# A change to a kernel

A Trainium2 kernel in raw Bass. Each change is traced through the code before it is run; then its result is given, and at the end why.

## The inputs

From the reference program:

~~~python
D_MODEL = 1024
BATCH = 1
SEQ = 2048
DEPTH = 1
MLA_HEADS = 8
MLA_Q_RANK = 256
MLA_KV_RANK = 128
MLA_NOPE_DIM = 64
MLA_ROPE_DIM = 32
MLA_QK_DIM = MLA_NOPE_DIM + MLA_ROPE_DIM
MLA_V_DIM = 64
MLA_WIDTH = MLA_HEADS * MLA_V_DIM
DSA_HEADS = 8
DSA_KV_HEADS = 2
DSA_HEAD_DIM = 64
DSA_WIDTH = DSA_HEADS * DSA_HEAD_DIM
DSA_ROT_DIM = DSA_HEAD_DIM // 4
IDX_HEADS = 8
IDX_DIM = 32
IDX_ROT_DIM = IDX_DIM // 4
INDEX_TOPK_MAX = 256
ROPE_THETA = 500000.0
Q_BLOCK = 128
NORM_EPS = 1e-6
IN_SPLITS = (
    MLA_Q_RANK, MLA_KV_RANK, MLA_ROPE_DIM, MLA_WIDTH,
    DSA_HEADS * DSA_HEAD_DIM, DSA_KV_HEADS * DSA_HEAD_DIM,
    DSA_KV_HEADS * DSA_HEAD_DIM, DSA_WIDTH,
    IDX_HEADS * IDX_DIM, IDX_DIM, IDX_HEADS,
    D_MODEL, D_MODEL,
)
D_IN = sum(IN_SPLITS)
N_MIXERS = 4
EPS = 1e-6
NEG = -1e30
BIG = 1e30
T5_BUCKETS = 32
T5_MAX_DIST = 128
ATTN_HEADS = 16
HEAD_DIM = D_MODEL // ATTN_HEADS
KV_HEADS = 4
GQA = ATTN_HEADS // KV_HEADS
SWA_WINDOW = 128
RWKV_HEAD = 64
def setup_inputs(seed=0):
    out = dict(first_inputs(seed))
    for name, value in second_inputs(seed + 1).items():
        if name != "x":
            out[name + "_2"] = value
    return out
def setup_inputs(seed=0):
    import zlib
    import numpy as np
    out = dict(_drawn_inputs(seed))
    spreads = {}
    factors = {'norm_gain': 8.0,
     'b_merge': 8.0,
     'mla_q_norm': 8.0,
     'mla_kv_norm': 8.0,
     'mla_q_gain': 8.0,
     'mla_k_gain': 8.0,
     'dsa_q_gain': 8.0,
     'dsa_k_gain': 8.0,
     'norm_g_2': 5.798,
     'a_sinks_2': 64.0}
    for name, (base, spread) in spreads.items():
        noise = np.random.default_rng([zlib.crc32(name.encode()), seed]).standard_normal(out[name].shape)
        drawn = base * np.exp(spread * noise) if base else spread * noise
        out[name] = __import__('jax').numpy.asarray(drawn.astype(out[name].dtype))
    for name, factor in factors.items():
        out[name] = (out[name] * factor).astype(out[name].dtype)
    return out
~~~

## The kernel

This version passes the check below. Parts that the changes do not touch are left out, as marked.

~~~python
import math
from contextlib import ExitStack
import numpy as np
import concourse.bass as bass
from concourse import mybir
from concourse.alu_op_type import AluOpType as ALU
F32 = mybir.dt.float32
F32R = mybir.dt.float32r
BF16 = mybir.dt.bfloat16
I32 = mybir.dt.int32
ACT = mybir.ActivationFunctionType
AX = mybir.AxisListType
P = 128
T = 2048
NT = T // P
D = 1024
KD = D // P
GT = 512
NG = T // GT
EPS = 1e-6
H = 8
QK, NOPE, ROPE_M = 96, 64, 32
HD = 64
KV = 2
IDX = 32
# ... lines 26 to 32 left out
WH, WKV, WG = 16, 4, 4
# ... lines 34 to 36 left out
class Sems:
    def __init__(self, nc):
        self.nc, self.live = nc, []
    def __call__(self, name, count=None):
        if count is None:
            self.live.append(self.nc.alloc_semaphore(name=name))
            return self.live[-1]
        return [self(f"{name}{i}") for i in range(count)]
    def end_stage(self):
# ... lines 46 to 51 stand in the diff
    return pe.matmul(out, l[0], r[0], start=False, stop=stop)
FREQS = [(ROPE_M, 0), (ROT_D, ROPE_M // 2), (ROT_I, ROPE_M // 2 + ROT_D // 2)]
# ... lines 54 to 62 left out
PARTS = [(A_COLS, 416 + IDX + H), (C_COLS, GT), (B_COLS, GT)]
# ... lines 64 to 81 left out
def stage_front(nc, sem, ident, a, h_dram, qkT, qbT, kbT, qiT, kiT, va, vb, wi, bias):
    n_slots = 12 * (NT + 2)
    uses = [("X", 0, 0), ("X", 0, 1)] + [front_turn(n) for n in range(n_slots) if front_turn(n) is not None]
    ring = {use: r for r, use in enumerate(uses)}
    place = lambda t, b: 6 * t + BLOCKS.index(b)
    S = 4
    stores_of = lambda z: 96 if BLOCKS[z % 6] == 5 else 32
    stored_until = lambda z: sum(stores_of(y) for y in range(z % S, z, S))
    with ExitStack() as c:
        sb = lambda n, s, d=F32: c.enter_context(nc.sbuf_tensor(f"b_{n}", s, d))
        wh = [sb(f"wh{x}", [P, KD, w], F32R) for x, (_, w) in enumerate(PARTS)]
        wl = [sb(f"wl{x}", [P, KD, w], F32R) for x, (_, w) in enumerate(PARTS)]
        uqs = [sb(f"uq_{n}", [P, 2, H * QK], F32R) for n in ("hi", "lo")]
        ukvs = [sb(f"ukv_{n}", [P, D], F32R) for n in ("hi", "lo")]
        xt = sb("xt", [P, 2, D])
# ... lines 97 to 102 left out
        ch = sb("ch", [P, 3, P], F32R)
# ... lines 104 to 115 left out
        gain = sb("gain", [P, KD])
# ... lines 117 to 119 left out
        ss, ms, sd, rs = (sb(n, [P, NT]) for n in ("ss", "ms", "sd", "rs"))
# ... lines 121 to 129 left out
        raw = [qk[:].rearrange("p a n -> p (a n)")[:, x * D:(x + 1) * D] for x in range(3)] + [
            sq[:, x * D:(x + 1) * D] for x in range(2)]
        slots = len(raw)
        n_w = 3 * KD // 2
        n_raw = n_w + 3
        const_in, gain_in, pos_in, freq_made, w_hi, w_lo, trig_r, trig, ident_made = (
            sem(f"b_{n}") for n in ("const_in", "gain_in", "pos_in", "freq_made", "w_hi", "w_lo", "trig_r", "trig",
                                    "ident_made"))
        bias.start(sem, c, p_u[0:WH, 2, 0:3 * P])
        w_in = sem("b_w_in", n_raw)
        x_in, h_stored = sem("b_x_in", 2), sem("b_h_stored", 2)
# ... lines 141 to 152 left out
        rows = lambda t: slice(t * P, (t + 1) * P)
# ... lines 154 to 159 left out
        def is_turned(eng, use):
            eng.wait_ge(turned, ring[use] + 1)
        def raw_of(x, k):
            return raw[(x * KD + k) // 2 % slots][:, k % 2 * GT:k % 2 * GT + PARTS[x][1]]
# ... lines 164 to 175 left out
            def load_x(t):
                if t >= 2:
                    is_turned(sp, ("X", t - 2, 1))
                sp.dma_start(xt[:, t % 2], a["x"][0][rows(t), :]).then_inc(x_in[t % 2], 16)
# ... lines 180 to 701 left out
    packed = True
# ... lines 703 to 718 left out
    steps, late = [], []
# ... lines 720 to 758 left out
    R, S = layer.depth, layer.split_ring
# ... lines 760 to 764 left out
    ring = lambda n, place: (n_b[n] + n + place) % B
    n_sub = lambda n, s: 4 * n + s
    with ExitStack() as c:
        sb = lambda n, s, d=F32: c.enter_context(nc.sbuf_tensor(f"{tag}_{n}", s, d))
# ... lines 769 to 776 left out
        spread = sb("spread", [P, 2, GT])
# ... lines 778 to 783 left out
        scored, moved, shifted, exped, turned, hi_done, lo_done, multiplied, inverted, inv_turned, spread_done, weighed, out_done = (
            sem(f"{tag}_{n}") for n in ("scored", "moved", "shifted", "exped", "turned", "hi_done",
                                        "lo_done", "multiplied", "inverted", "inv_turned", "spread_done",
                                        "weighed", "out_done"))
        stored, lowered = sem(f"{tag}_stored", 2), sem(f"{tag}_lowered")
        n_s = [sum(-(-k // GT) for u in units[:n] for k in u["keys"]) for n in range(len(units) + 1)]
        output_read = weighed if layer.packed else out_done
        layer.setup(nc, sem, ident, c, dict(exped=exped, inverted=inverted, multiplied=multiplied, moved=moved,
                                            lo_done=lo_done, n_b=n_b, n_s=n_s))
# ... lines 793 to 987 left out
    scale = QK ** -0.5
    def __init__(self, qkT, va, oT, bias_job):
        self.qkT, self.va, self.oT, self.bias_job = qkT, va, oT, bias_job
        self.of = [(h, NG - 1 - g if h % 2 else g) for h in range(H) for g in range(NG)]
        self.units = [dict(keys=[P * (NG * g + s + 1) for s in range(4)],
                           blocks=[(j, max(0, j - 4 * g)) for j in range(4 * g + 4)])
                      for _, g in self.of]
    def setup(self, nc, sem, ident, ctx, sems):
        sb = lambda n, s, d=F32: ctx.enter_context(nc.sbuf_tensor(f"mla_{n}", s, d))
# ... lines 997 to 1032 left out
        for half in range(2):
# ... lines 1034 to 1073 left out
    steps, given = [("W", 0), ("W", 1)], 0
# ... lines 1075 to 1086 left out
        before, after = tiles[n - 1] if n else None, tiles[n - 2] if n >= 2 else None
# ... lines 1088 to 1112 left out
        sb = lambda n, s, d=F32: c.enter_context(nc.sbuf_tensor(f"i_{n}", s, d))
        hT = [sb(f"hT_{n}", [P, NT, KD, P], F32R) for n in ("hi", "lo")]
        ws = sb("ws", [P, KD, P])
        wh = sb("wh", [P, 2, KD, P], F32R)
        wl = sb("wl", [P, 2, KD, P], F32R)
# ... lines 1118 to 1125 left out
        bias = sb("bias", [P, T], BF16)
# ... lines 1127 to 1147 left out
        k_in, stored, bias_in, w_loaded, w_hi, w_split, filled, evacuated = (
            sem(f"i_{n}") for n in ("k_in", "stored", "bias_in", "w_loaded", "w_hi", "w_split", "filled",
                                    "evacuated"))
        q_in, h_in, g_stored = sem("i_q_in", 2), sem("i_h_in", NG), sem("i_g_stored", 2)
        consts, scored, relued, summed, masked, started, signed, stepped, counted, turned, made, fixed = (
            sem(f"i_{n}") for n in ("consts", "scored", "relued", "summed", "masked", "started", "signed",
                                    "stepped", "counted", "turned", "made", "fixed"))
# ... lines 1155 to 1415 left out
class Dsa(Attention):
    scale = HD ** -0.5
    def __init__(self, qbT, kbT, vb, mask, oT):
        self.qbT, self.kbT, self.vb, self.mask, self.oT = qbT, kbT, vb, mask, oT
        self.units = [dict(keys=[P * (t + 1)] * 4, blocks=[(j, 0) for j in range(t + 1)])
                      for t in range(NT) for g in range(KV)]
    def setup(self, nc, sem, ident, ctx, sems):
        sb = lambda n, s, d=F32: ctx.enter_context(nc.sbuf_tensor(f"dsa_{n}", s, d))
        self.nc, self.sems = nc, sems
        self.q = sb("q", [P, 2, H, P], F32R)
        self.k_hi = sb("k_hi", [P, KV, T], F32R)
# ... lines 1427 to 1437 left out
        at = slice(t * P, (t + 1) * P)
        for half in range(2):
# ... lines 1440 to 1448 left out
        at, blocks = slice(group * GT, (group + 1) * GT), slice(4 * group, 4 * group + 4)
# ... lines 1450 to 1468 left out
    def bias(self, n, s, k0, w):
# ... lines 1470 to 1472 left out
    def store(self, n):
        t, g = n // KV, n % KV
        rows = self.oT[g * 4 * HD:(g + 1) * 4 * HD, t * P:(t + 1) * P]
# ... lines 1476 to 1486 left out
class BiasJob:
    pieces = 4
    def __init__(self, nc, ctx, one_hot, table, spread):
        self.nc, self.one_hot, self.table, self.spread = nc, one_hot, table, spread
        self.row = ctx.enter_context(nc.sbuf_tensor("t_row", [WH, 3 * P], F32))
    def start(self, sem, ctx, ps):
        sb = lambda n, s: ctx.enter_context(self.nc.sbuf_tensor(f"t_{n}", s, F32))
        self.hot, self.tab = sb("hot", [32, 3 * P]), sb("tab", [32, WH])
        self.ps = ps
        self.loaded, self.product, self.filled = (sem(f"t_{n}") for n in ("loaded", "product", "filled"))
# ... lines 1497 to 1512 left out
        self.stored = sem("t_stored")
# ... lines 1514 to 1521 left out
CHUNKS = 3
# ... lines 1523 to 1532 left out
def band_block(n):
    m, d = divmod(n, 3)
    u = m - 6
    if d == 0 or not 0 <= u < UNITS or (u < WKV and d == 1):
        return None
# ... lines 1538 to 1544 stand in the diff
        if band_block(n) is not None:
            uses.append(("B",) + band_block(n))
# ... lines 1547 to 1559 stand in the diff
        kh = sb("kh", [P, WKV, 3, P], F32R)
        kl = sb("kl", [P, WKV, 3, P], F32R)
        v = sb("v", [P, 4, WKV, P], F32R)
        probs = sb("probs", [P, 3, 4, 2 * P])
        th = sb("th", [P, 3, 4, P], F32R)
# ... lines 1565 to 1572 stand in the diff
        inv = sb("inv", [P, 3, 4])
        p_p = c.enter_context(nc.psum_tensor("win_p_p", [P, 2, GT], F32))
# ... lines 1575 to 1595 stand in the diff
            eng.wait_ge(released[ring[use] % 3], ring[use] // 3 + 1)
        def is_turned(eng, use):
            eng.wait_ge(turned, ring[use] + 1)
        @block.sync
        def _(sp):
# ... lines 1601 to 1620 stand in the diff
                    load_x(t)
                u = m - 2 * WKV
                if u >= 0:
                    t, g = divmod(u, WKV)
# ... lines 1625 to 1630 stand in the diff
        def _(pool):
            flat = spread.rearrange("h r u -> h (r u)")[:, P - 1:P - 1 + P * (3 * P - 1)]
            toeplitz = flat.rearrange("h (q u) -> q h u", u=3 * P - 1)[:, :, 0:2 * P]
            pool.dma_start(b[:], toeplitz).then_inc(bias_in, 16)
# ... lines 1635 to 1680 left out
        def _(pe):
# ... lines 1682 to 1698 left out
            def project(t, ch, part):
                use = CHUNKS * t + ch
                if part == 0:
                    if ch == 0:
                        free(pe, ("X", t, 0))
                        free(pe, ("X", t, 1))
# ... lines 1705 to 1714 stand in the diff
                t, g = divmod(u, WKV)
# ... lines 1716 to 1770 left out
        def _(act):
# ... lines 1772 to 1829 left out
            def lower_half(u):
# ... lines 1831 to 1833 left out
                nc.scalar.activation(lower[0:HD, u % 2], p_o[HD:P], ACT.Copy).then_inc(lowered, 1)
# ... lines 1835 to 1845 stand in the diff
                    use = n // 4 - 1
                    evacuate(use // CHUNKS, use % CHUNKS)
# ... lines 1848 to 1851 left out
                for use in band_turns(n):
# ... lines 1853 to 1858 stand in the diff
                use = CHUNKS * t + ch
                p = p_p[:, use % 2]
                if ch == 0:
                    dve.wait_ge(v_hi, t + 1)
# ... lines 1863 to 1892 left out
            def largest(u):
# ... lines 1894 to 1898 left out
                for x in range(4):
                    dve.wait_ge(scored, 2 * u + x // 2 + 1)
                    nc.vector.tensor_tensor_reduce(
                        out=probs[:, u % 3, x, k0:], in0=p_s[:, x // 2, x % 2, k0:], in1=b[:, 4 * g + x, k0:],
                        scale=1.0, scalar=sink8[:, 4 * g + x:4 * g + x + 1], op0=ALU.add, op1=ALU.max,
# ... lines 1904 to 1915 left out
            def join(u):
                dve.wait_ge(lowered, u + 1)
                if u >= 2:
                    dve.wait_ge(stored[u % 2], 16 * (u // 2))
                nc.vector.tensor_tensor(ot[0:HD, u % 2], p_o[0:HD], lower[0:HD, u % 2], ALU.add).then_inc(out_done, 1)
            for use in (("X", 0, 0), ("X", 0, 1)):
                turn(use)
# ... lines 1923 to 1934 stand in the diff
                    split_probs(*band_block(n - 1))
# ... lines 1936 to 1943 left out
                if d == 0 and 0 <= m - 7 < UNITS:
# ... lines 1945 to 1965 stand in the diff
        x = sb("x", [P, 2, D])
        junk = sb("junk", [P, D])
        ss, ms, sd = (sb(n, [P, NT]) for n in ("ss", "ms", "sd"))
# ... lines 1969 to 1974 stand in the diff
            sem(f"m_{n}") for n in ("w_hi", "w_lo", "gated", "o_hi", "o_lo", "branched", "weighed", "summed", "a_hi",
                                    "a_lo", "filled", "added", "squared", "meaned", "rooted"))
        block = c.enter_context(nc.Block())
        rows = lambda t: slice(t * P, (t + 1) * P)
# ... lines 1979 to 1984 stand in the diff
            return wh[:, n - KD], wl[:, n - KD]
        @block.sync
        def _(sp):
# ... lines 1988 to 2007 left out
            def load_x(t):
                if t >= 2:
                    sp.wait_ge(stored[t % 2], 16 * (t // 2))
                    sp.wait_ge(squared, t - 1)
                sp.dma_start(x[:, t % 2], residual[rows(t), :]).then_inc(x_in[t % 2], 16)
# ... lines 2013 to 2018 stand in the diff
            for n in range(1, KD):
# ... lines 2020 to 2023 left out
            for n in range(KD, 2 * KD):
# ... lines 2025 to 2030 stand in the diff
            for g in range(2, n_groups + 1):
                for n in range(4 * g, min(4 * g + 4, 4 * n_groups)):
# ... lines 2033 to 2041 stand in the diff
                sp.wait_ge(stored[p], 16 * (NT // 2))
# ... lines 2043 to 2078 left out
        def _(act):
# ... lines 2080 to 2095 left out
            def square(t):
                act.wait_ge(added, t + 1)
                if t >= 1:
                    act.wait_ge(squared, t)
                else:
                    act.wait_ge(w_lo, 2 * KD)
# ... lines 2102 to 2107 stand in the diff
                round_weights(n)
            round_a(0)
            round_o(1)
            for n in range(KD, 2 * KD):
                round_weights(n)
# ... lines 2113 to 2121 stand in the diff
            for n in range(2 * n_groups):
                pool.wait_ge(o_hi, n + 1)
                nc.gpsimd.tensor_tensor(ol[:, n % 2], o[:, n % 2], oh[:, n % 2].bitcast(F32),
                                        ALU.subtract).then_inc(o_lo, 1)
        @block.vector
        def _(dve):
# ... lines 2128 to 2151 left out
            def add(t):
                dve.wait_ge(x_in[t % 2], 16 * (t // 2 + 1))
                dve.wait_ge(filled, t + 1)
                nc.vector.tensor_tensor(x[:, t % 2], p_y[:, t % 2].rearrange("p a b -> p (a b)"), x[:, t % 2],
                                        ALU.add).then_inc(added, 1)
            def mean(t):
                dve.wait_ge(squared, t + 1)
                nc.vector.tensor_scalar(ms[:, t:t + 1], ss[:, t:t + 1], 1.0 / D, EPS, ALU.mult,
                                        ALU.add).then_inc(meaned, 1)
# ... lines 2161 to 2166 stand in the diff
                split_weights(n)
# ... lines 2168 to 2174 left out
            for g in range(1, n_groups + 1):
                if g >= 2 and g < n_groups:
                    for f in range(KD):
# ... lines 2178 to 2236 stand in the diff
                sp.dma_start(x[:, t % 2], x1[rows(t), :]).then_inc(r_in[t % 2], 16)
# ... lines 2238 to 2262 stand in the diff
            load_r(0)
# ... lines 2264 to 2274 left out
        def _(pe):
            def open_group(g):
                pe.wait_ge(h_in[g % 2], 32 * (g // 2 + 1))
                for b in range(BANKS):
# ... lines 2279 to 2286 stand in the diff
                    last.then_inc(z_made, 1)
            def multiply(t):
                g, s = t // 2, slice(t % 2 * P, (t % 2 + 1) * P)
                if t >= 2:
                    pe.wait_ge(added, t - 1)
# ... lines 2292 to 2308 left out
        def _(act):
# ... lines 2310 to 2316 left out
            def round_a(g):
                if g >= 1:
                    act.wait_ge(filled, 2 * g)
                for b in range(BANKS):
                    act.wait_ge(gated, BANKS * g + b + 1)
                    nc.scalar.activation(ah[:, 2 * b:2 * b + 2], a[:, 2 * b:2 * b + 2], ACT.Copy).then_inc(a_hi, 1)
            def square(t):
                act.wait_ge(added, t + 1)
                if t >= 1:
                    act.wait_ge(squared, t)
# ... lines 2327 to 2344 stand in the diff
                square(2 * g - 1)
                round_a(g)
                if g + 1 < n_groups:
# ... lines 2348 to 2360 left out
        def _(dve):
# ... lines 2362 to 2366 left out
            def add(t):
# ... lines 2368 to 2372 left out
                nc.vector.tensor_scalar(ms[:, t:t + 1], ss[:, t:t + 1], 1.0 / D, EPS, ALU.mult,
                                        ALU.add).then_inc(meaned, 1)
            def finish(t):
                dve.wait_ge(rooted, t + 1)
                nc.vector.reciprocal(fs[:, t:t + 1], sd[:, t:t + 1])
# ... lines 2378 to 2398 stand in the diff
                    finish(t)
# ... lines 2400 to 2403 left out
def program(nc, a, out):
    with ExitStack() as c:
        sem = Sems(nc)
        dram = lambda n, *s, d=F32: nc.dram_tensor(f"scratch_{n}", s, d).ap()
        gates = dram("gates", 3072, T)
# ... lines 2409 to 2413 left out
        oaT, obT = dram("oaT", H * HD, T), dram("obT", H * HD, T)
        x1 = dram("x1", T, D)
        h2T, o2T = dram("h2T", 2, P, KD, T), dram("o2T", WH * HD, T)
        spread = dram("spread", WH, P, 3 * P)
        ident = c.enter_context(nc.sbuf_tensor("ident", [P, P], F32))
        rs = c.enter_context(nc.sbuf_tensor("rs_2", [P, NT], F32))
        with ExitStack() as c1:
            bias = BiasJob(nc, c1, a["one_hot"], a["t5_table_2"], spread)
            stage_front(nc, sem, ident, a, h_dram, qkT, qbT, kbT, qiT, kiT, va, vb, wi, bias)
            sem.end_stage()
            stage_attention(nc, sem, "mla", ident, Mla(qkT, va, oaT, bias))
            sem.end_stage()
        stage_index(nc, sem, ident, qiT, kiT, wi, mask, h_dram, a["w_in"][0],
                    a["b_merge"][0].rearrange("a n -> (a n)"), gates)
# ... lines 2428 to 2440 stand in the diff
    w = given["w_in"][0]
    packed = np.zeros((3, KD, P, GT), w.dtype)
    for part, (columns, _) in enumerate(PARTS):
# ... lines 2444 to 2450 stand in the diff
    w = np.stack([w_mla, w_dsa]).reshape(2, 4, P, KD, P)
    return np.ascontiguousarray(w.transpose(3, 2, 0, 1, 4).reshape(KD, P, D))
_INS = ["x", "positions", "norm_gain", "w_in", "b_merge", "mla_q_norm", "mla_w_uq", "mla_kv_norm",
# ... lines 2454 to 2456 left out
def kernel(**inputs):
# ... lines 2458 to 2460 left out
    given = {name: np.ascontiguousarray(inputs[name]) for name in _INS}
# ... lines 2462 to 2472 left out
~~~

## The check

Each version is built for the chip and then run in the instruction-level simulator with its race detector on. The run must end, and the outputs must be finite and agree with the reference within bounds. A version can fail by a data race, a semaphore race, a deadlock, NaN or inf, wrong values, a read of memory that it has not written, or a refusal by the build. The simulator fills memory that was never written with NaN and refuses most reads of bytes that still belong to an earlier tile.

## Change 1, to the kernel above

~~~diff
--- before.py
+++ after.py
@@ -46,6 +46,16 @@
         self.nc.clear_and_free_semaphores(self.live)
         self.nc.all_engine_barrier()
         self.live = []
+class Space:
+    def __init__(self, nc, *ranges):
+        self.nc, self.ranges = nc, [list(r) for r in ranges]
+    def __call__(self, name, shape, dtype=F32):
+        size = -(-math.prod(shape[1:]) * (2 if dtype == BF16 else 4) // 32) * 32
+        for r in self.ranges:
+            if r[1] - r[0] >= size:
+                r[0] += size
+                return self.nc.alloc_sbuf_tensor_at(name, shape, dtype, offset=r[0] - size)
+        raise ValueError(f"no room for {name}")
 def mm3(pe, out, l, r, start, stop):
     pe.matmul(out, l[0], r[1], start=start, stop=False)
     pe.matmul(out, l[1], r[0], start=False, stop=False)
@@ -1538,7 +1548,27 @@
     return u, d - 1
 def block_index(u, j):
     return u if u < WKV else WKV + 2 * (u - WKV) + j
-def stage_banded(nc, sem, ident, x1, rs, gain_dram, w_in, spread, sinks, hT, oT):
+class FinalInputs:
+    def __init__(self, nc, at, band, w_z, hT, oT):
+        self.w_z, self.hT, self.oT, self.gain = w_z, hT, oT, band.gain
+        self.zh, self.zl = (nc.alloc_sbuf_tensor_at(f"f_z{half}", [P, KD, D], F32R, offset=at + 2 * BAND_W * x)
+                            for x, half in enumerate("hl"))
+        self.hs = nc.alloc_sbuf_tensor_at("f_hs", [P, 2, 2, KD, 2 * P], F32R, offset=at + 4 * BAND_W)
+        self.x = nc.alloc_sbuf_tensor_at("f_x", [P, 2, D], F32, offset=at + 6 * BAND_W)
+        self.a = nc.alloc_sbuf_tensor_at("f_a", [P, KD, 2 * P], F32, offset=at + 6 * BAND_W + 8192)
+        self.z_in = [nc.alloc_semaphore(name=f"f_z_in{k}") for k in range(KD)]
+        self.h_in = [nc.alloc_semaphore(name=f"f_h_in{x}") for x in range(2)]
+        self.a_in = nc.alloc_semaphore(name="f_a_in")
+    def load_z(self, sp, k):
+        sp.dma_start(self.x[:, k % 2], self.w_z[k * P:(k + 1) * P, :]).then_inc(self.z_in[k], 16)
+    def load_h(self, sp, g):
+        for half in range(2):
+            sp.dma_start(self.hs[:, g % 2, half].bitcast(F32), self.hT[half, :, :, g * 2 * P:(g + 1) * 2 * P])\
+                .then_inc(self.h_in[g % 2], 16)
+    def load_a(self, sp, g):
+        sp.dma_start(self.a[:], self.oT.rearrange("(k p) t -> p k t", p=P)[:, :, g * 2 * P:(g + 1) * 2 * P])\
+            .then_inc(self.a_in, 16)
+def stage_banded(nc, sem, ident, x1, rs, band, spread, hT, oT, at, final):
     n_slots = 3 * (UNITS + 7)
     uses = [("X", 0, 0), ("X", 0, 1)]
     for n in range(n_slots):
@@ -1547,13 +1577,13 @@
         uses += band_turns(n)
     ring = {use: r for r, use in enumerate(uses)}
     with ExitStack() as c:
-        sb = lambda n, s, d=F32: c.enter_context(nc.sbuf_tensor(f"win_{n}", s, d))
-        wh = sb("wh", [P, CHUNKS, KD, GT], F32R)
-        wl = sb("wl", [P, CHUNKS, KD, GT], F32R)
-        b = sb("bias", [P, WH, 2 * P])
-        xt = sb("xt", [P, 2, D])
+        space = Space(nc, (at + 6 * BAND_W + 8192, nc.sbuf_usable_end))
+        sb = lambda n, s, d=F32: space(f"win_{n}", s, d)
+        wh, wl, xt, gain, sink, x_in, const_in = (band.wh, band.wl, band.xt, band.gain, band.sink, band.x_in,
+                                                  band.const_in)
         xh = sb("xh", [P, 2, KD, P], F32R)
         xl = sb("xl", [P, 2, KD, P], F32R)
+        b = sb("bias", [P, WH, 2 * P])
         kd = sb("kd", [P, WKV, 2, HD])
         qs = sb("qs", [P, 2, KD, P], F32R)
         qT = sb("qT", [P, WH, P], F32R)
@@ -1565,8 +1595,6 @@
         tl = sb("tl", [P, 3, 4, P], F32R)
         ot = sb("ot", [P, 2, GT])
         lower = sb("lower", [P, 2, GT])
-        gain = sb("gain", [P, KD])
-        sink = sb("sink", [P, WH])
         sink8 = sb("sink8", [P, WH])
         maxes, shift, sink_arg, e_sink, sums, total = (
             sb(n, [P, 3, 4]) for n in ("maxes", "shift", "sink_arg", "e_sink", "sums", "total"))
@@ -1575,21 +1603,22 @@
         p_t = c.enter_context(nc.psum_tensor("win_p_t", [P, 3, GT], F32))
         p_s = c.enter_context(nc.psum_tensor("win_p_s", [P, 2, 2, 2 * P], F32))
         p_o = c.enter_context(nc.psum_tensor("win_p_o", [P, GT], F32))
-        w_in_done = sem("win_w_in", CHUNKS * KD // 2)
-        x_in, x_stored, stored = (sem(f"win_{n}", 2) for n in ("x_in", "x_stored", "stored"))
+        w_in_done = sem("win_w_in", KD // 2)
+        x_stored, stored = (sem(f"win_{n}", 2) for n in ("x_stored", "stored"))
+        z_hi, z_lo = sem("win_z_hi"), sem("win_z_lo")
         released = sem("win_released", 3)
-        (const_in, bias_in, w_hi, w_split, x_hi, projected, k_dup, v_hi, q_hi, evacuated, turned, k_hi,
+        (bias_in, w_hi, w_split, x_hi, projected, k_dup, v_hi, q_hi, evacuated, turned, k_hi,
          scored, moved, shifted, sink_shifted, exped, p_hi, multiplied, summed, inverted, x_normed, normed, lowered,
          out_done) = (
             sem(f"win_{n}") for n in
-            ("const_in", "bias_in", "w_hi", "w_split", "x_hi", "projected", "k_dup", "v_hi", "q_hi",
+            ("bias_in", "w_hi", "w_split", "x_hi", "projected", "k_dup", "v_hi", "q_hi",
              "evacuated", "turned", "k_hi", "scored", "moved", "shifted", "sink_shifted", "exped", "p_hi",
              "multiplied", "summed", "inverted", "x_normed", "normed", "lowered", "out_done"))
         block = c.enter_context(nc.Block())
-        columns = [WH * HD, 0, GT]
+        last_slot, late = 12 * NT + 2, CHUNKS - 1
         raw = [probs[:, x].rearrange("p h k -> p (h k)") for x in range(3)] + [
             x[:].rearrange("p a n -> p (a n)") for x in (ot, lower)]
-        raw_of = lambda ch, k: raw[(ch * KD + k) // 2 % 5][:, k % 2 * GT:(k % 2 + 1) * GT]
+        raw_of = lambda k: raw[k // 2][:, k % 2 * GT:(k % 2 + 1) * GT]
         tile_of = lambda u: u // WKV
         first_key = lambda u: P if tile_of(u) == 0 else 0
         def free(eng, use):
@@ -1601,20 +1630,10 @@
             def load_x(t):
                 if t >= 2:
                     is_turned(sp, ("X", t - 2, 1))
-                sp.dma_start(xt[:, t % 2], x1[t * P:(t + 1) * P, :]).then_inc(x_in[t % 2], 16)
-            load_x(0)
-            sp.dma_start(gain[:], gain_dram.rearrange("(k p) -> p k", p=P),
-                         allow_slow_non_contiguous=True).then_inc(const_in, 16)
-            sp.dma_start(sink[:], sinks.partition_broadcast(P)).then_inc(const_in, 16)
-            view = w_in.rearrange("(k p) n -> p k n", p=P)
-            for ch in range(CHUNKS):
-                for k in range(0, KD, 2):
-                    n = (ch * KD + k) // 2
-                    if n >= 5:
-                        sp.wait_ge(w_split, 2 * (n - 5) + 2)
-                    sp.dma_start(raw[n % 5].rearrange("p (k n) -> p k n", k=2),
-                                 view[:, k:k + 2, columns[ch]:columns[ch] + GT]).then_inc(w_in_done[n], 16)
-            load_x(1)
+                band.load_x(sp, t)
+            for n in range(KD // 2):
+                sp.dma_start(raw[n], band.w_qkv[late * KD // 2 + n]).then_inc(w_in_done[n], 16)
+            z_after = {52: (0, 1), 58: (2,), 59: (3, 4), 60: (5,), 61: (6, 7)}
             for m in range(2 * WKV + UNITS):
                 t = m // WKV + 2
                 if m % WKV == 0 and t < NT:
@@ -1625,6 +1644,20 @@
                     sp.wait_ge(out_done, u + 1)
                     sp.dma_start(oT[g * 4 * HD:(g + 1) * 4 * HD, t * P:(t + 1) * P].rearrange("(h d) t -> d h t", d=HD),
                                  ot[0:HD, u % 2].rearrange("p (h t) -> p h t", t=P)).then_inc(stored[u % 2], 16)
+                for k in z_after.get(u, ()):
+                    if k < 2:
+                        is_turned(sp, ("X", NT - 1, 1))
+                    else:
+                        sp.wait_ge(z_lo, k - 1)
+                    final.load_z(sp, k)
+                if u == 58:
+                    sp.wait_ge(projected, CHUNKS * NT)
+                    for p in range(2):
+                        sp.wait_ge(x_stored[p], 64)
+                        sp.wait_ge(stored[p], 64)
+                    final.load_h(sp, 0)
+                    final.load_a(sp, 0)
+                    final.load_h(sp, 1)
             for p in range(2):
                 sp.wait_ge(stored[p], 16 * UNITS // 2)
         @block.gpsimd
@@ -1705,10 +1738,10 @@
                     if use >= 2:
                         pe.wait_ge(evacuated, use - 1)
                 for k in (2 * part, 2 * part + 1):
-                    if t == 0:
-                        pe.wait_ge(w_split, ch * KD + k + 1)
+                    if t == 0 and ch == late:
+                        pe.wait_ge(w_split, k + 1)
                     last = mm3(nc.tensor, p_p[:, use % 2], (xh[:, t % 2, k], xl[:, t % 2, k]),
-                               (wh[:, ch, k], wl[:, ch, k]), start=k == 0, stop=k == KD - 1)
+                               (wh[ch][:, k], wl[ch][:, k]), start=k == 0, stop=k == KD - 1)
                 if part == 3:
                     last.then_inc(projected, 1)
             def score(u):
@@ -1835,11 +1868,15 @@
             turn(("X", 0, 0))
             turn(("X", 0, 1))
             act.wait_ge(const_in, 32)
-            for ch in range(CHUNKS):
-                for k in range(KD):
-                    act.wait_ge(w_in_done[(ch * KD + k) // 2], 16)
-                    nc.scalar.activation(wh[:, ch, k], raw_of(ch, k), ACT.Copy,
-                                         scale=gain[:, k:k + 1]).then_inc(w_hi, 1)
+            def round_z(k):
+                if k == 0:
+                    act.wait_ge(projected, CHUNKS * NT)
+                act.wait_ge(final.z_in[k], 16)
+                nc.scalar.activation(final.zh[:, k], final.x[:, k % 2], ACT.Copy,
+                                     scale=gain[:, k:k + 1]).then_inc(z_hi, 1)
+            for k in range(KD):
+                act.wait_ge(w_in_done[k // 2], 16)
+                nc.scalar.activation(wh[late][:, k], raw_of(k), ACT.Copy, scale=gain[:, k:k + 1]).then_inc(w_hi, 1)
             for n in range(n_slots):
                 m, d = divmod(n, 3)
                 if n and n % 4 == 0 and n <= 12 * NT:
@@ -1853,6 +1890,8 @@
                     turn(use)
                 if d and 0 <= m - 4 < UNITS:
                     exponentials(m - 4, d - 1)
+                if n >= last_slot and (n - last_slot) % 2 == 0 and (n - last_slot) // 2 < KD:
+                    round_z((n - last_slot) // 2)
         @block.vector
         def _(dve):
             def evacuate(t, ch):
@@ -1923,12 +1962,16 @@
             dve.wait_ge(const_in, 32)
             nc.vector.tensor_scalar(sink8[:], sink[:], 1 / BAND_SCALE, None, ALU.mult)
             dve.drain()
-            for ch in range(CHUNKS):
-                for k in range(KD):
-                    dve.wait_ge(w_hi, ch * KD + k + 1)
-                    nc.vector.scalar_tensor_tensor(out=wl[:, ch, k], in0=raw_of(ch, k),
-                                                   scalar=gain[:, k:k + 1], in1=wh[:, ch, k].bitcast(F32),
-                                                   op0=ALU.mult, op1=ALU.subtract).then_inc(w_split, 1)
+            def split_z(k):
+                dve.wait_ge(z_hi, k + 1)
+                nc.vector.scalar_tensor_tensor(out=final.zl[:, k], in0=final.x[:, k % 2], scalar=gain[:, k:k + 1],
+                                               in1=final.zh[:, k].bitcast(F32), op0=ALU.mult,
+                                               op1=ALU.subtract).then_inc(z_lo, 1)
+            for k in range(KD):
+                dve.wait_ge(w_hi, k + 1)
+                nc.vector.scalar_tensor_tensor(out=wl[late][:, k], in0=raw_of(k), scalar=gain[:, k:k + 1],
+                                               in1=wh[late][:, k].bitcast(F32), op0=ALU.mult,
+                                               op1=ALU.subtract).then_inc(w_split, 1)
             for n in range(n_slots + 1):
                 m, d = divmod(n, 3)
                 if n and band_block(n - 1) is not None:
@@ -1945,21 +1988,41 @@
                     join(m - 7)
                 if d == 1 and 0 <= m - 5 < UNITS:
                     invert(m - 5)
-def stage_merge(nc, sem, oaT, obT, gates, w_branch, w_out, residual, out, rs):
+                if n > last_slot and (n - last_slot) % 2 == 1 and (n - last_slot) // 2 < KD:
+                    split_z((n - last_slot) // 2)
+BAND_W = 16384
+class BandInputs:
+    def __init__(self, nc, ctx, at, x1, gain, sinks, w_qkv):
+        self.x1, self.gain_dram, self.sinks, self.w_qkv = x1, gain, sinks, w_qkv
+        self.gain = ctx.enter_context(nc.sbuf_tensor("win_gain", [P, KD], F32))
+        self.sink = ctx.enter_context(nc.sbuf_tensor("win_sink", [P, WH], F32))
+        self.wh, self.wl = ([nc.alloc_sbuf_tensor_at(f"win_w{half}{ch}", [P, KD, GT], F32R,
+                                                     offset=at + BAND_W * (2 * ch + x)) for ch in range(CHUNKS)]
+                            for x, half in enumerate("hl"))
+        self.xt = nc.alloc_sbuf_tensor_at("win_xt", [P, 2, D], F32, offset=at + 2 * CHUNKS * BAND_W)
+        self.const_in = nc.alloc_semaphore(name="win_const_in")
+        self.x_in = [nc.alloc_semaphore(name=f"win_x_in{x}") for x in range(2)]
+    def load_consts(self, sp):
+        sp.dma_start(self.gain[:], self.gain_dram).then_inc(self.const_in, 16)
+        sp.dma_start(self.sink[:], self.sinks.partition_broadcast(P)).then_inc(self.const_in, 16)
+    def load_x(self, sp, t):
+        sp.dma_start(self.xt[:, t % 2], self.x1[t * P:(t + 1) * P, :]).then_inc(self.x_in[t % 2], 16)
+def stage_merge(nc, sem, oaT, obT, gates, w_branch, w_out, residual, out, rs, at, band):
     GO = 2 * P
     n_groups = T // GO
     KO = 4
     with ExitStack() as c:
-        sb = lambda n, s, d=F32: c.enter_context(nc.sbuf_tensor(f"m_{n}", s, d))
+        space = Space(nc, (at, nc.sbuf_usable_end))
+        sb = lambda n, s, d=F32: space(f"m_{n}", s, d)
         bh = sb("bh", [P, KD, 2, KO, P], F32R)
         bl = sb("bl", [P, KD, 2, KO, P], F32R)
-        wh = sb("wh", [P, KD, D], F32R)
-        wl = sb("wl", [P, KD, D], F32R)
         o = sb("o", [P, 2, KO, GO])
         gate = sb("gate", [P, 2, KO, GO])
         oh = sb("oh", [P, 2, KO, GO], F32R)
         ol = sb("ol", [P, 2, KO, GO], F32R)
         m = sb("m", [P, 2, 2, 2, GO])
+        wh = sb("wh", [P, KD, D], F32R)
+        wl = sb("wl", [P, KD, D], F32R)
         merged = sb("merged", [P, KD, GO])
         ah = sb("ah", [P, KD, GO], F32R)
         al = sb("al", [P, KD, GO], F32R)
@@ -1969,6 +2032,8 @@
         p_b = c.enter_context(nc.psum_tensor("m_p_b", [P, 4, 2, GO], F32))
         p_y = c.enter_context(nc.psum_tensor("m_p_y", [P, 2, 2, GT], F32))
         w_in = sem("m_w_in", 2 * KD)
+        n_band = 2 * KD // 2
+        band_in, band_hi, band_lo = sem("m_band_in", n_band), sem("m_band_hi"), sem("m_band_lo")
         o_in, m_in, x_in, stored = (sem(f"m_{n}", 2) for n in ("o_in", "m_in", "x_in", "stored"))
         (w_hi, w_lo, gated, o_hi, o_lo, branched, weighed, summed, a_hi, a_lo, filled, added, squared, meaned,
          rooted) = (
@@ -1979,6 +2044,8 @@
         tok = lambda g: slice(g * GO, (g + 1) * GO)
         raw = [x[:, 0], x[:, 1], junk[:]]
         slots = len(raw)
+        band_raw = [y.rearrange("p k t -> p (k t)") for y in (o[:, 0], o[:, 1], gate[:, 0], gate[:, 1])]
+        band_part = lambda n: band_raw[n // 2 % 4][:, n % 2 * GT:(n % 2 + 1) * GT]
         def halves_of(n):
             if n < KD:
                 return tuple(y[:, n].rearrange("p x k f -> p (x k f)") for y in (bh, bl))
@@ -2013,6 +2080,8 @@
             def store(t):
                 sp.wait_ge(added, t + 1)
                 sp.dma_start(out[rows(t), :], x[:, t % 2]).then_inc(stored[t % 2], 16)
+            def load_band(n):
+                sp.dma_start(band_raw[n % 4], band.w_qkv[n]).then_inc(band_in[n], 16)
             load_w(0)
             load_o(0)
             load_m(0)
@@ -2025,6 +2094,7 @@
                 load_w(n)
                 if n < KD + 6:
                     load_m(n - KD + 2)
+            band.load_consts(sp)
             sp.wait_ge(w_lo, 2 * KD)
             load_x(0)
             load_x(1)
@@ -2033,9 +2103,20 @@
                     if n % 4 == 0:
                         load_o(g)
                     load_m(n)
+                if g == n_groups:
+                    sp.wait_ge(o_lo, 2 * n_groups)
+                    for n in range(4):
+                        load_band(n)
                 for t in (2 * g - 4, 2 * g - 3):
                     store(t)
+                    if t == NT - 3:
+                        for n in range(4, n_band):
+                            sp.wait_ge(band_lo, 2 * (n - 4) + 2)
+                            load_band(n)
                     load_x(t + 2)
+            sp.wait_ge(summed, KD * n_groups)
+            band.load_x(sp, 0)
+            band.load_x(sp, 1)
             store(NT - 2)
             store(NT - 1)
             for p in range(2):
@@ -2102,6 +2183,15 @@
                 nc.scalar.activation(junk[:], x[:, t % 2], ACT.Square, accum_out=ss[:, t:t + 1]).then_inc(squared, 1)
                 act.wait_ge(meaned, t + 1)
                 nc.scalar.activation(sd[:, t:t + 1], ms[:, t:t + 1], ACT.Sqrt).then_inc(rooted, 1)
+            def round_band(ch):
+                if ch == 0:
+                    act.wait_ge(band.const_in, 32)
+                    act.wait_ge(branched, KD * n_groups)
+                for k in range(KD):
+                    n = KD * ch + k
+                    act.wait_ge(band_in[n // 2], 16)
+                    nc.scalar.activation(band.wh[ch][:, k], band_part(n), ACT.Copy,
+                                         scale=band.gain[:, k:k + 1]).then_inc(band_hi, 1)
             round_weights(0)
             round_o(0)
             for n in range(1, KD):
@@ -2113,9 +2203,13 @@
             for g in range(1, n_groups + 1):
                 if g + 1 < n_groups:
                     round_o(g + 1)
+                if g == n_groups - 1:
+                    round_band(0)
                 square(2 * g - 2)
                 if g < n_groups:
                     round_a(g)
+                if g == n_groups - 1:
+                    round_band(1)
                 square(2 * g - 1)
         @block.gpsimd
         def _(pool):
@@ -2161,6 +2255,13 @@
             def invert(t):
                 dve.wait_ge(rooted, t + 1)
                 nc.vector.reciprocal(rs[:, t:t + 1], sd[:, t:t + 1])
+            def split_band(ch):
+                for k in range(KD):
+                    n = KD * ch + k
+                    dve.wait_ge(band_hi, n + 1)
+                    nc.vector.scalar_tensor_tensor(out=band.wl[ch][:, k], in0=band_part(n),
+                                                   scalar=band.gain[:, k:k + 1], in1=band.wh[ch][:, k].bitcast(F32),
+                                                   op0=ALU.mult, op1=ALU.subtract).then_inc(band_lo, 1)
             split_weights(0)
             gate_group(0)
             for n in range(1, KD):
@@ -2178,59 +2279,56 @@
                         weigh(g, f)
                 if g + 1 < n_groups:
                     gate_group(g + 1)
+                if g == n_groups - 1:
+                    split_band(0)
                 add(2 * g - 2)
                 mean(2 * g - 2)
                 add(2 * g - 1)
                 if g < n_groups:
                     split_a(g)
+                if g == n_groups - 1:
+                    split_band(1)
                 invert(2 * g - 2)
                 mean(2 * g - 1)
                 invert(2 * g - 1)
-def stage_final(nc, sem, hT, oT, x1, gain_dram, w_z, w_out, final_gain, out):
+def stage_final(nc, sem, given, x1, w_out, final_gain, out, at):
     GO = 2 * P
     n_groups = T // GO
     BANKS = KD // 2
     with ExitStack() as c:
-        sb = lambda n, s, d=F32: c.enter_context(nc.sbuf_tensor(f"f_{n}", s, d))
-        zh = sb("zh", [P, KD, D], F32R)
-        zl = sb("zl", [P, KD, D], F32R)
+        space = Space(nc, (at + 6 * BAND_W + 16384, nc.sbuf_usable_end))
+        sb = lambda n, s, d=F32: space(f"f_{n}", s, d)
+        zh, zl, hs, a, x, h_in, a_in = given.zh, given.zl, given.hs, given.a, given.x, given.h_in, given.a_in
         oh = sb("oh", [P, KD, D], F32R)
         ol = sb("ol", [P, KD, D], F32R)
-        hs = sb("hs", [P, 2, 2, KD, GO], F32R)
-        a = sb("a", [P, KD, GO])
         z = sb("z", [P, 2, 2, GO])
         ah = sb("ah", [P, KD, GO], F32R)
         al = sb("al", [P, KD, GO], F32R)
-        x = sb("x", [P, 2, D])
-        gain = sb("gain", [P, KD])
         f_gain = sb("f_gain", [P, D])
         junk = sb("junk", [P, D], BF16)
         ss, ms, sd, fs = (sb(n, [P, NT]) for n in ("ss", "ms", "sd", "fs"))
         p_z = c.enter_context(nc.psum_tensor("f_p_z", [P, BANKS, 2, GO], F32))
         p_y = c.enter_context(nc.psum_tensor("f_p_y", [P, 2, 2, GT], F32))
-        z_in, w_in = sem("f_z_in", KD), sem("f_w_in", KD)
-        h_in, r_in, stored = (sem(f"f_{n}", 2) for n in ("h_in", "r_in", "stored"))
-        (const_in, a_in, z_hi, z_lo, w_hi, w_lo, z_made, opened, gated, a_hi, a_lo, filled, added, squared, meaned,
+        w_in = sem("f_w_in", KD)
+        r_in, stored = (sem(f"f_{n}", 2) for n in ("r_in", "stored"))
+        (const_in, w_hi, w_lo, z_made, opened, gated, a_hi, a_lo, filled, added, squared, meaned,
          rooted, done) = (
-            sem(f"f_{n}") for n in ("const_in", "a_in", "z_hi", "z_lo", "w_hi", "w_lo", "z_made", "opened", "gated",
+            sem(f"f_{n}") for n in ("const_in", "w_hi", "w_lo", "z_made", "opened", "gated",
                                     "a_hi", "a_lo", "filled", "added", "squared", "meaned", "rooted", "done"))
         block = c.enter_context(nc.Block())
         rows = lambda t: slice(t * P, (t + 1) * P)
         raw = [x[:, 0], x[:, 1], f_gain[:]]
         slots = len(raw)
-        by_column = lambda n: raw[n % slots].rearrange("p (k n) -> p k n", n=P)
         @block.sync
         def _(sp):
             def load_h(g):
                 if g >= 2:
                     sp.wait_ge(z_made, BANKS * (g - 1))
-                for half in range(2):
-                    sp.dma_start(hs[:, g % 2, half].bitcast(F32), hT[half, :, :, g * GO:(g + 1) * GO])\
-                        .then_inc(h_in[g % 2], 16)
+                given.load_h(sp, g)
             def load_a(g):
                 if g >= 1:
                     sp.wait_ge(a_lo, BANKS * g)
-                sp.dma_start(a[:], oT.rearrange("(k p) t -> p k t", p=P)[:, :, g * GO:(g + 1) * GO]).then_inc(a_in, 16)
+                given.load_a(sp, g)
             def load_r(t):
                 if t >= 2:
                     sp.wait_ge(stored[t % 2], 16 * (t // 2))
@@ -2238,25 +2336,10 @@
             def store(t):
                 sp.wait_ge(done, t + 1)
                 sp.dma_start(out[rows(t), :], x[:, t % 2]).then_inc(stored[t % 2], 16)
-            sp.dma_start(gain[:], gain_dram.rearrange("(k p) -> p k", p=P),
-                         allow_slow_non_contiguous=True).then_inc(const_in, 16)
-            view = w_z.rearrange("(k p) n -> p k n", p=P)
-            for n in range(KD):
-                if n >= slots:
-                    sp.wait_ge(z_lo, n - slots + 1)
-                sp.dma_start(by_column(n), view[:, :, n * P:(n + 1) * P]).then_inc(z_in[n], 16)
-                if n == 0:
-                    load_h(0)
-                if n == 3:
-                    load_a(0)
-                    load_h(1)
             for k in range(KD):
-                n = KD + k
-                if n - slots < KD:
-                    sp.wait_ge(z_lo, n - slots + 1)
-                else:
+                if k >= slots:
                     sp.wait_ge(w_lo, k - slots + 1)
-                sp.dma_start(raw[n % slots], w_out[rows(k), :]).then_inc(w_in[k], 16)
+                sp.dma_start(raw[k % slots], w_out[rows(k), :]).then_inc(w_in[k], 16)
             load_a(1)
             sp.wait_ge(w_lo, KD)
             sp.dma_start(f_gain[:], final_gain.partition_broadcast(P)).then_inc(const_in, 16)
@@ -2279,8 +2362,6 @@
                     if g >= 1:
                         pe.wait_ge(opened, BANKS * (g - 1) + b + 1)
                     for f in (2 * b, 2 * b + 1):
-                        if g == 0:
-                            pe.wait_ge(z_lo, f + 1)
                         for k in range(KD):
                             last = mm3(nc.tensor, p_z[:, b, f % 2], [w[:, k, f * P:(f + 1) * P] for w in (zh, zl)],
                                        (hs[:, g % 2, 0, k], hs[:, g % 2, 1, k]), start=k == 0, stop=k == KD - 1)
@@ -2327,18 +2408,11 @@
                 nc.scalar.activation(junk[:], x[:, t % 2], ACT.Square, accum_out=ss[:, t:t + 1]).then_inc(squared, 1)
                 act.wait_ge(meaned, t + 1)
                 nc.scalar.activation(sd[:, t:t + 1], ms[:, t:t + 1], ACT.Sqrt).then_inc(rooted, 1)
-            act.wait_ge(const_in, 16)
-            for n in range(KD):
-                act.wait_ge(z_in[n], 16)
-                for k in range(KD):
-                    last = nc.scalar.activation(zh[:, k, n * P:(n + 1) * P], by_column(n)[:, k], ACT.Copy,
-                                                scale=gain[:, k:k + 1])
-                last.then_inc(z_hi, 1)
             silu(0)
             round_a(0)
             for k in range(KD):
                 act.wait_ge(w_in[k], 16)
-                nc.scalar.activation(oh[:, k], raw[(KD + k) % slots], ACT.Copy).then_inc(w_hi, 1)
+                nc.scalar.activation(oh[:, k], raw[k % slots], ACT.Copy).then_inc(w_hi, 1)
             silu(1)
             for g in range(1, n_groups):
                 square(2 * g - 2)
@@ -2378,21 +2452,12 @@
                 dve.drain()
                 nc.vector.scalar_tensor_tensor(out=x[:, t % 2], in0=x[:, t % 2], scalar=fs[:, t:t + 1],
                                                in1=f_gain[:], op0=ALU.mult, op1=ALU.mult).then_inc(done, 1)
-            dve.wait_ge(const_in, 16)
-            for n in range(KD):
-                dve.wait_ge(z_hi, n + 1)
-                for k in range(KD):
-                    s = slice(n * P, (n + 1) * P)
-                    last = nc.vector.scalar_tensor_tensor(out=zl[:, k, s], in0=by_column(n)[:, k],
-                                                          scalar=gain[:, k:k + 1], in1=zh[:, k, s].bitcast(F32),
-                                                          op0=ALU.mult, op1=ALU.subtract)
-                last.then_inc(z_lo, 1)
             split_a(0)
             for k in range(KD):
                 dve.wait_ge(w_hi, k + 1)
-                nc.vector.tensor_tensor(ol[:, k], raw[(KD + k) % slots], oh[:, k].bitcast(F32),
+                nc.vector.tensor_tensor(ol[:, k], raw[k % slots], oh[:, k].bitcast(F32),
                                         ALU.subtract).then_inc(w_lo, 1)
-            dve.wait_ge(const_in, 32)
+            dve.wait_ge(const_in, 16)
             for g in range(1, n_groups):
                 for t in (2 * g - 2, 2 * g - 1):
                     add(t)
@@ -2428,13 +2493,17 @@
         sem.end_stage()
         stage_attention(nc, sem, "dsa", ident, Dsa(qbT, kbT, vb, mask, obT))
         sem.end_stage()
-        stage_merge(nc, sem, oaT, obT, gates, a["w_branch_p"], a["w_out"][0], a["x"][0], x1, rs)
+        w_in, qkv = a["a_w_in_2"][0], (WH + 2 * WKV) * HD
+        band_space = c.enter_context(ExitStack())
+        band = BandInputs(nc, band_space, -(-(nc.sbuf_base + 128) // 64) * 64, x1, a["norm_g_2_p"], a["a_sinks_2"][0],
+                          a["w_qkv_p"])
+        at = -(-nc.sbuf_base // 64) * 64
+        final = FinalInputs(nc, at, band, w_in[:, qkv:qkv + D], h2T, o2T)
+        stage_merge(nc, sem, oaT, obT, gates, a["w_branch_p"], a["w_out"][0], a["x"][0], x1, rs, at, band)
         sem.end_stage()
-        w_in, qkv = a["a_w_in_2"][0], (WH + 2 * WKV) * HD
-        stage_banded(nc, sem, ident, x1, rs, a["norm_g_2"][0], w_in, spread, a["a_sinks_2"][0], h2T, o2T)
+        stage_banded(nc, sem, ident, x1, rs, band, spread, h2T, o2T, at, final)
         sem.end_stage()
-        stage_final(nc, sem, h2T, o2T, x1, a["norm_g_2"][0], w_in[:, qkv:qkv + D], a["a_w_out_2"][0],
-                    a["final_g_2"], out[0])
+        stage_final(nc, sem, final, x1, a["a_w_out_2"][0], a["final_g_2"], out[0], at)
         sem.end_stage()
 def front_layouts(given):
     by_part = lambda x, n: np.ascontiguousarray(x.reshape(n, P).T)
@@ -2444,7 +2513,10 @@
         for c0, n, at in columns:
             packed[part, :, :, at:at + n] = w[:, c0:c0 + n].reshape(KD, P, n)
     packed = packed.reshape(3 * KD // 2, 2, P, GT).transpose(0, 2, 1, 3).reshape(3 * KD // 2, P, 2 * GT)
-    return {"w_front_p": np.ascontiguousarray(packed), "norm_gain_p": by_part(given["norm_gain"], KD),
+    columns = [(WH * HD, GT), (0, GT), (GT, GT)]
+    qkv = np.stack([given["a_w_in_2"][0][:, c0:c0 + n] for c0, n in columns]).reshape(CHUNKS * KD // 2, 2, P, GT)
+    qkv = np.ascontiguousarray(qkv.transpose(0, 2, 1, 3).reshape(CHUNKS * KD // 2, P, 2 * GT))
+    return {"w_qkv_p": qkv, "norm_g_2_p": by_part(given["norm_g_2"], KD), "w_front_p": np.ascontiguousarray(packed), "norm_gain_p": by_part(given["norm_gain"], KD),
             "c_gain_p": by_part(np.concatenate([given["mla_q_norm"][0], given["mla_kv_norm"][0]]), 3),
             "positions_p": by_part(given["positions"], NT)}
 def branch_layout(w_mla, w_dsa):
~~~

### Trace

1. Hunks in order.
- `Space` places tensors at fixed offsets.
- `FinalInputs` fixes `zh`, `zl`, `hs`, `x`, `a` and owns `z_in`, `h_in`, `a_in`.
- `stage_banded` takes weights and `xt` from `band`, splits only chunk 2 itself, and loads `final` data near its end.
- `BandInputs` is new.
- `stage_merge` gains `load_band`, `round_band`, `split_band` and the `xt` preload, and its `wh`/`wl` move after `m`.
- `stage_final` drops its z split.
- `program` rewires the stages, and `front_layouts` adds `w_qkv_p` and `norm_g_2_p`.

2. Address map, with W = 16384 = 8\*512\*4.
- Band: `wh0` 0, `wl0` W, `wh1` 2W, `wl1` 3W, `wh2` 4W, `wl2` 5W, `xt` 6W..6W+8192.
- Final: `zh` 0..2W, `zl` 2W..4W, `hs` 4W..6W (2\*2\*8\*256\*4 = 32768), `x` 6W..6W+8192, `a` 6W+8192..6W+16384.
- Merge: `bh` 0..2W, `bl` 2W..4W, `o`, `gate`, `oh`, `ol` at 8192 each up to 6W, `m` 6W..6W+8192.
- Banded's space starts at 6W+8192. Its first tensor is `xh`, 2\*8\*128\*4 = 8192 bytes, the exact bytes of `final.a`.

3. Do the two bases agree? One is ceil64(base+128), the other ceil64(base+96) after 32-byte `gain` and 64-byte `sink`. `ident` and `rs` add 576 bytes, a multiple of 64, so with an aligned start they agree.

4. Space. Banded: 106496 + `xh`/`xl` 16384 + bias 16384 + `kd` 2048 + `qs` 8192 + `qT` 8192 + `kh`/`kl` 12288 + `v` 8192 + `probs` 12288 + `th`/`tl` 12288 + `ot`/`lower` 8192 + small 512 = 211456. With 672 below it, 212128 against about 208 KiB (224 less 16 KiB). The visible merge tensors give 209088 + 672 = 209760, and final about 207776. All fit.

5. Weight layout. `w_qkv_p` index ch\*4+k//2, halves k%2, columns 1024, 0, 512, matches the removed `columns` list. Each piece is [128, 1024] and each `band_raw` is 4\*256 = 1024 wide. Banded reads pieces 8..11 into `raw[0..3]`, which `raw_of(k)` reads. The lines that declare the new arrays are left out.

6. Merge: may `o` and `gate` be overwritten? `sp.wait_ge(o_lo, 2 * n_groups)` needs all 16 halves, and the pool subtract follows `o_hi`. The body of `gate_group`, presumably the reader of `gate` before `gated`, is left out. `round_band(0)` waits for `branched` 64 before writing over `bh`, so all branch matmuls are complete.

7. Merge: is there a cycle? ACT at g=7 stops in `round_band(0)` until SP reaches g=8. Before that SP needs `load_x(12)` and `load_x(13)`, meaning `squared` 11 and 12, given by squares 10 and 11 at ACT g=6. DVE does `split_band(0)` (`band_lo` 8), `add(12)`, `mean(12)`, `add(13)`. SP then stores 12, loads x(14) on `squared` 13, stores 13, and loads pieces 4..7 on `band_lo` 2, 4, 6, 8. ACT's `round_band(1)` precedes `square(13)`, while `load_x(15)`, which needs `squared` 14, comes after those loads. No visible cycle.

8. `xt` preload over `m`: `summed` 64 is awaited, 8 per group by name; its increment is left out. x1 tiles 0 and 1 are in DRAM, since `load_x(14)` and `load_x(15)` waited for seven stores on each parity. `x_in` and `const_in` are outside `Sems.live`, so `end_stage` does not clear them through that list. Counts continue at 16 for tiles 0 and 1.

9. Banded z chain. `load_z(0)` and `load_z(1)` at u=52 wait for X(15,1) turned, so `xt` is free. `round_z(k)` runs at n=194+2k, `split_z(k)` at 195+2k, at most 209 of 212. `join(58)` is at n=195, 59 at 198, 60 at 201, 61 at 204.
- k=2 needs `z_lo` 1 (n=195).
- k=3 and 4 need 2 and 3 (197, 199), and are read at 200 and 202.
- k=5 needs 4 (201), read at 204.
- k=6 and 7 need 5 and 6 (203, 205), read at 206 and 208.
No cycle. `round_z(0)` waits for `projected` 48, which frees the weights of chunks 0 and 1.

10. At u=58 SP waits `projected` 48, `x_stored[p]` 64 and `stored[p]` 64. `stored` 64 is four units per parity, u = 0..7, the oT tokens 0..255 that `load_a(0)` reads. `x_stored` 64 matches two tiles per parity if hi and lo halves give 32 a tile: tiles 0..3, what `load_h(0)` and `load_h(1)` read. `hs` replaces `wh2`/`wl2`, read by the projections, and `projected` closes that.

11. Who still reads `xh` when `load_a(0)` writes `a` over both its slots? PE's reads end with `projected`. Another reader is the store of the halves to `hT`, counted by `x_stored`. The final stage consumes `hT[half]` as hi and lo operands, so `xh[:, 0]` and `xh[:, 1]` of tiles 14 and 15 are DMA sources. The issuing lines are left out; the SP program, fully printed, does not contain them.

12. Is tile 14's or 15's store ordered before `load_a(0)`? At 32 a tile, completion of eight tiles per parity is 256; SP asks for 64, met after tile 2 or 3. A slot's reuse by tile t+2 would wait for tile t, but no tile 16 or 17 exists. `projected` 48 proves the matmuls, not the stores. `out_done` 59 runs through scores, probabilities and `join`, none printed as waiting for `x_stored`. At 16 or 64 per tile, 64 still falls short of all tiles.

13. Could DMA order close it? The Trainium skill's DMA page states that two DMAs are not ordered even on one engine or queue, and that the completion semaphore is the only ordering available. The store's read of `xh` and the load's write of `a` are thus unordered unless a left-out line makes something SP awaits depend on the last `x_stored`. A wait at the end of another engine's program would not hold SP at u=58.

14. Final stage: `const_in` now counts only `f_gain`, 16. The dropped `z_lo` waits are replaced by the stage barrier after `split_z(7)`. `x` slots, last read by `split_z(6)` and `split_z(7)`, are free for `w_out`. `h_in` 32 and `a_in` 16 carry over correctly.

15. Weighing: merge overlays, both pipelines and space close on what is printed. What remains is `load_a(0)` over `xh`, guarded against the matmul reads but not against the last two tiles' `hT` stores. Values would probably still be right, because those stores usually finish earlier, but a race detector should see two unordered accesses. Forecast: a data race in the banded stage at u=58. The doubt is the unseen code that issues the stores.

Verdict before the run: it fails with a data race (chance of passing: 36 in 100).

### Result

The version failed with a data race.

~~~text
RaceCondition: Single-core race (core 0)
WRITE(f_a_28957) without proper synchronization with prior op READ(win_xh_32762) that updates win_x_stored0 to 240, but this WRITE only waited on win_x_stored0 >= 224 since its last clear or decrement (416 increments before that are not counted). Both are SDMA packets (numbered per (queue, engine) ring, over the whole run, in the order their producers registered them): prior is packets on SWDGE queue 0 (qPoolDynamic) engines 0,1,2,3,4,5,6,7,8,9,10,11,12,13,14,15 (#139 on engine 0); current is packets on HWDGE queue of SP (qSPDynamicHW) engines 0,1,2,3,4,5,6,7,8,9,10,11,12,13,14,15 (#886 on eng [cut]
Prior Instruction I-33464 :  PL DMACopy wait:S[win_released0]>=63 out=[dt.float32@scratch_h2T_set+1792:[[2048, 1024], [1, 1], [1, 128]]] in=[dt.float32@win_xh_32762_set:[[2048, 128], [128, 8], [1, 128]]] queue=qPoolDynamic mode=Copy oob_is_err=True cce_op=AluOpType.bypass single_packet=False ant_dge_precooked=False  update:S[win_x_stored0]+=16
Current Instruction I-32950 :  SP DMACopy out=[dt.float32@f_a_28957_set:[[2048, 128], [256, 8], [1, 256]]] in=[dt.float32@scratch_o2T_set:[[2048, 128], [262144, 8], [1, 256]]] queue=qSPDynamicHW mode=Copy oob_is_err=True cce_op=AluOpType.bypass single_packet=False ant_dge_precooked=True  update:S[f_a_in]+=16
~~~

## Trying a fix

Steps 11 to 13 found this fault. The prior READ of `win_xh` takes `win_x_stored0` to 240, the first half of tile 14 at 32 a tile; the WRITE of `f_a` was ordered only after 224, seven tiles. The message is cut after both engine lists. SP must await all 256 on both parities before `load_a(0)`.

~~~diff
--- before.py
+++ after.py
@@ -1654,5 +1654,5 @@
                     sp.wait_ge(projected, CHUNKS * NT)
                     for p in range(2):
-                        sp.wait_ge(x_stored[p], 64)
+                        sp.wait_ge(x_stored[p], 16 * NT)
                         sp.wait_ge(stored[p], 64)
                     final.load_h(sp, 0)
~~~

`16 * NT` is 256, the total of eight tiles at 32 on each parity, so both slots of `xh` are read out before `final.a` is written; it also covers tiles 0 to 3 for `load_h`. No space or semaphore changes. The risk is a deadlock if Pool's last stores, in left-out lines, depend on SP work after u=58. Those stores follow tile 15's turns, so this seems unlikely. A hidden fault in the final stage remains possible. Chance of passing: 88 in 100.

The patched version passed the check.

The pass confirms that awaiting every `x_stored` count before `load_a(0)` removes the race and brings no deadlock; the patched version was not run on a chip. The patch cures the fault. It orders slightly more than the fault needs: `load_h(0)` and `load_h(1)` read only tiles 0 to 3, but now wait for all stores too. By the same rule, keeping the waits for 64 and adding waits for 256 on both parities just before `final.load_a(sp, 0)` would also do; that version was not run. The forecast's "Those stores follow tile 15's turns" guesses at left-out lines.

## Why change 1 failed

The deciding rule is in the Trainium skill's DMA page. Within one ring a later write comes after an earlier read, but nothing orders DMAs on different rings. The store is on Pool's queue and the load on SP's, so the load had to be ordered after the store's full completion count. Before the change `a` was the final stage's own tensor, loaded only after `end_stage` and its all-engine barrier, so no load of it ran inside the banded stage. A chip could store o2T data as h2T hi halves. How likely that is was not measured.

The trace in hindsight. Steps 11 to 13 decided it. They rested on left-out store lines, and the message settles that doubt: the store is on `qPoolDynamic`, and nothing that SP awaited covers its increment.

Step 13 states its rule too broadly. On one ring the store's read would come before the load's later write; its conclusion holds here because the two DMAs are on different queues.

Step 4 is off: "With 672 below it, 212128". By step 3's rounding `at` is 704 above the assumed start, so banded is 212160, merge 209792 and final 207808. All still fit under about 212,800.

Step 15's "those stores usually finish earlier" is a guess. Steps 6 and 8 leaned on the unseen `gate_group` and `summed` lines; the patched version's pass raises no objection to them in the simulator. No second fault was named.

To carry over. When a prefetch is placed over an earlier stage's buffer, list every reader of those bytes, outgoing DMAs included, and check that the prefetch is ordered after the last of them, as well as after the writes of the data that it reads.
